# A change to a kernel

A Trainium2 kernel in raw Bass. Each change is traced through the code before it is run; then its result is given, and at the end why.

## The inputs

From the reference program:

~~~python
D_MODEL = 1024
BATCH = 1
SEQ = 256
DEPTH = 2
MEM_LEN = 256
GROUP_WIDTH = D_MODEL // 2
D_MIX = 3 * GROUP_WIDTH
MOBA_HEAD_DIM = 64
MOBA_HEADS = GROUP_WIDTH // MOBA_HEAD_DIM
MOBA_BLOCK = 256
MOBA_TOPK = 3
MOBA_Q_CHUNK = 16
HGRN_HEAD_DIM = 128
HGRN_HEADS = GROUP_WIDTH // HGRN_HEAD_DIM
HGRN_CHUNK = 64
MEM_HEAD_DIM = 128
MEM_HEADS = GROUP_WIDTH // MEM_HEAD_DIM
ROPE_THETA = 500000.0
ROPE_DIM = MOBA_HEAD_DIM // 4
NORM_EPS = 1e-6
IN_COLS = 3 * GROUP_WIDTH + 3 * GROUP_WIDTH + GROUP_WIDTH + D_MIX
CHUNK = 64
RMS_EPS = 1e-6
DN_HEADS = 4
DN_DK = 128
DN_DV = 128
DN_CONV = 4
DN_QKV = 2 * DN_HEADS * DN_DK + DN_HEADS * DN_DV
DN_VAL = DN_HEADS * DN_DV
RET_HEADS = 4
RET_DK = 128
RET_DV = 128
RET_QK = RET_HEADS * RET_DK
RET_VAL = RET_HEADS * RET_DV
ROPE_BASE = 10000.0
GN_EPS = 1e-5
POOL_WINDOWS = (2, 4, 8, 16)
POOL_GROUPS = 4
POOL_GROUP = 128
POOL_WIDTH = POOL_GROUPS * POOL_GROUP
N_BRANCH = 3
D_FF = -(-8 * D_MODEL // (3 * 256)) * 256
def setup_inputs(seed=0):
    out = dict(first_inputs(seed))
    for name, value in second_inputs(seed + 1).items():
        if name != "x":
            out[name + "_2"] = value
    return out
def setup_inputs(seed=0):
    import zlib
    import numpy as np
    out = dict(_drawn_inputs(seed))
    spreads = {}
    factors = {'moba_q_norm': 8.0,
     'moba_k_norm': 8.0,
     'hgrn_o_norm': 3.495,
     'mem_norm_g': 8.0,
     'mem_q_norm': 8.0,
     'mem_k_norm': 8.0,
     'hgrn_lb_logits': 3.122,
     'dn_out_norm_2': 3.759,
     'ret_out_norm_2': 3.28}
    for name, (base, spread) in spreads.items():
        noise = np.random.default_rng([zlib.crc32(name.encode()), seed]).standard_normal(out[name].shape)
        drawn = base * np.exp(spread * noise) if base else spread * noise
        out[name] = __import__('jax').numpy.asarray(drawn.astype(out[name].dtype))
    for name, factor in factors.items():
        out[name] = (out[name] * factor).astype(out[name].dtype)
    return out
~~~

## The kernel

This version passes the check below. Parts that the changes do not touch are left out, as marked.

~~~python
import numpy as np
import concourse.bass as bass
from concourse import mybir
from contextlib import ExitStack
P = 128
S = 256
TT = S // P
D = 1024
KD = D // P
DEPTH = 2
G = D // 2
MEM = 256
# ... lines 13 to 20 left out
SLOTS = 4
# ... lines 22 to 113 left out
GROUPS_2 = [("RQ", KD), ("RK", KD), ("Q", KD), ("K", KD), ("V", KD), ("RV", KD), ("PU", KD), ("RG", KD), ("DZ", KD)] \
    + [(f"G{j}", KD) for j in (2, 3, 4, 5, 0)] + [(f"BP{j}", NH) for j in range(2)] + [(f"BR{j}", NH) for j in range(2)] \
    + [("G1", KD)] + [(f"BD{j}", NH) for j in range(2)] \
    + [("M0", KD), ("M1", KD)] + [(f"F{j}", KD) for j in range(FF_G)] + [("E0", KF), ("E1", KF)]
GROUPS = [(f"A{l}.{g}", k) for l in range(DEPTH) for g, k in GROUPS_1] + [(f"B{l}.{g}", k) for l in range(DEPTH) for g, k in GROUPS_2]
GROUP_NO = {g: n for n, (g, _) in enumerate(GROUPS)}
# ... lines 120 to 123 left out
COL_2.update({f"G{j}": 4616 + 512 * j for j in range(6)})
BA_COL = 2048
def weight_units():
    out = []
    for g, (_, k) in enumerate(GROUPS):
# ... lines 129 to 135 left out
UNITS = weight_units()
SPLIT_MIX = {f"B{l}.{g}" for l in range(DEPTH) for g in COL_2}
SPLIT_A = {f"A{l}.{g}" for l in range(DEPTH) for g, _ in GROUPS_1}
BRANCHES = {f"B{l}.B{b}{j}" for l in range(DEPTH) for b in "PRD" for j in range(2)}
RING_MIX = SPLIT_MIX | BRANCHES
SPLIT = SPLIT_A | RING_MIX | {f"B{l}.{g}" for l in range(DEPTH) for g in ["M0", "M1"] + [f"F{j}" for j in range(FF_G)] + ["E0", "E1"]}
MIX_HI = 2
MIX_UNITS = {l: [u for u, (g, _, _) in enumerate(UNITS) if GROUPS[g][0] in RING_MIX and GROUPS[g][0][1] == str(l)] for l in range(DEPTH)}
AHEAD = 2
PART_K = 2
PARTS = [(u, k, min(PART_K, nk - k)) for u, (g, _, nk) in enumerate(UNITS) if GROUPS[g][0] in SPLIT for k in range(0, nk, PART_K)]
def halves_until(u):
    return sum(-(-nk // PART_K) for _, _, nk in UNITS[:u + 1])
def parts_until(u):
    return sum(1 for v, _, _ in PARTS if v <= u)
# ... lines 151 to 154 left out
def last_unit(group):
    return max(u for u, (g, _, _) in enumerate(UNITS) if g == GROUP_NO[group])
def first_unit(group):
    return min(u for u, (g, _, _) in enumerate(UNITS) if g == GROUP_NO[group])
def mixer_program(nc, w, out):
    F = mybir.dt.float32
# ... lines 161 to 165 left out
    with ctx:
        def sb(name, shape, dt=F):
            return ctx.enter_context(nc.sbuf_tensor(name, shape, dt))
        def sem(name):
            return ctx.enter_context(nc.semaphore(name))
        wt = sb("wt", [P, SLOTS, UNIT_K, F32_COLS])
        wt_byte = nc.sbuf_base - 4 * SLOTS * UNIT_K * F32_COLS
# ... lines 173 to 175 left out
        x = sb("x", [P, TT, D])
# ... lines 177 to 204 left out
        def region(at, *shape):
            n = int(np.prod(shape))
            assert at + n <= ARENA
            v = arena[:, at:at + n]
            if len(shape) == 1:
                return v
            names = "abcd"[:len(shape)]
            return v.rearrange(f"p ({' '.join(names)}) -> p {' '.join(names)}",
                               **{c: s for c, s in zip(names[:-1], shape[:-1])})
        R1 = {g: 1024 * n for n, g in enumerate(["QH", "FH", "IH", "QA", "KA", "VA", "QM", "Z0", "Z1", "Z2", "KM", "VM"])}
# ... lines 215 to 222 left out
        a_QT, a_KT, a_S, a_PT, a_o, a_hi = take(2048), take(1024), take(3072), take(3072), take(1024), take(2048)
        assert at <= ARENA, at
        mem_hat = region(a_memh, TT, KD, P)
        mem_s = region(a_memT, TT, KD, P)
        dtmp, etmp = region(a_memT, NH, S), region(a_memT + 1024, NH, S)
        qs, ks, cum = region(a_qs, NH, S), region(a_ks, NH, S), region(a_B, NH, S)
        qmul = [region(a_qm + 512 * i, NH, P) for i in range(2)]
        kmul = [region(a_km + 512 * i, NH, P) for i in range(2)]
        ks_back = region(a_km + 1024, NH, P)
        flips, both_st = region(a_lo, 2 * P), region(a_lo + 2 * P, NH, P)
# ... lines 233 to 238 stand in the diff
        xs = region(a_S, TT, D)
        sq = region(R1["KA"], 2048)
        o_tmp = region(a_o, TT, G)
        km_sq, qm_sq, z_sig = region(R1["Z0"], 8, P), region(a_S, 8, P), region(R1["KM"], TT, G)
        qk_sq = region(R1["Z0"], 2048)
        names_2 = ["Q", "K", "V", "DZ", "RQ", "RK", "RV", "RG", "PU", "G0", "G1", "G2", "G3", "G4", "G5"]
# ... lines 245 to 267 left out
        g_mp, g_fp = region(b_e + 2048, D), region(b_gf, D)
        pw = region(b_pw, 4, P)
        late_turns = region(b_turn, 4 * P)
        def turn(n):
            v = early_turns[:, (n - 1) * P:n * P] if n < 3 else late_turns[:, (n - 3) * P:(n - 2) * P]
            return v[:, None, :].to_broadcast([P, NH, P])
        xs2 = region(b_e, TT, D)
# ... lines 275 to 279 left out
        wt_rest = nc.alloc_sbuf_tensor_at("wt_rest", [P, SLOTS, UNIT_K, F32_COLS], FR, offset=wt_byte)
        wt_hi = [part(f"wt_hi{i}", [b_x + 2048, b_c + 1024, b_ml, b_kt][i], UNIT_K, F32_COLS) for i in range(SLOTS)]
# ... lines 282 to 288 left out
        mem_hi, mem_rest = part("mem_hi", a_PT, TT, KD, P), part("mem_rest", a_memT, TT, KD, P)
# ... lines 290 to 297 left out
        mres = region(R2["Q"], TT, D)
# ... lines 299 to 301 left out
        sum_hi = [part(f"sum_hi{j}", R2[f"G{4 + j}"], TT, 4, P) for j in range(2)]
        sum_rest = [part(f"sum_rest{j}", R2[f"G{2 + j}"], TT, 4, P) for j in range(2)]
        def reg(blk, g):
            return region((R1 if blk == "A" else R2)[g], TT, F32_COLS)
        def heads(v, n=NH):
            return v.rearrange("p t (h d) -> p (t h) d", h=n)
        gp = ctx.enter_context(nc.psum_tensor("gp", [P, 4, F32_COLS], F))
# ... lines 309 to 314 stand in the diff
        step_read = [sem(f"step_read{i}") for i in range(4)]
        pow_asked, pow_given = sem("pow_asked"), sem("pow_given")
        v_chain, a_chain = sem("v_chain"), sem("a_chain")
        out_done = sem("out_done")
        w_rounded, w_split = sem("w_rounded"), sem("w_split")
        named = {}
        pow_widths = []
        def sig(name):
            if name not in named:
                named[name] = sem(name)
            return named[name]
        def computed(step):
            return step_done, STEP_NO[step] + 1
        def read_out(step):
            return step_read[STEP_NO[step] % 4], STEP_NO[step] // 4 + 1
        def bank(step, *dims):
            v = mp[:, STEP_NO[step] % 4]
            if len(dims) == 2:
                n = dims[0] * dims[1]
                return v[:, 0:n].rearrange("p (a b) -> p a b", a=dims[0])
            return v[:, 0:dims[0]] if dims else v
        def group_bank(group, t):
            return gp[:, 2 * (GROUP_NO[group] % 2) + t]
        def summed(group):
            return w_used, halves_until(last_unit(group))
        def part_used(u, k):
            return w_used, halves_until(u - 1) + k // PART_K + 1
        def taken(group):
            return group_read[GROUP_NO[group] % 2], GROUP_NO[group] // 2 + 1
        def mixer_index(u):
            name = GROUPS[UNITS[u][0]][0]
            return MIX_UNITS[int(name[1])].index(u) if name in RING_MIX else None
        def first_index(u):
            return u - first_unit(f"A{GROUPS[UNITS[u][0]][0][1]}.KM")
        def rounded_part(u):
            if u == last_unit(f"A{DEPTH - 1}.O1"):
                return final_hi
            if GROUPS[UNITS[u][0]][0] in SPLIT_A:
                return out_hi[u % 2] if first_index(u) in (24, 25, 28, 29) else first_hi[u % 2]
            i = mixer_index(u)
            if i is None:
                return wt_hi[u % SLOTS]
            return wt_hi[i] if MIX_HI <= i < 2 * MIX_HI else mix_hi[i % MIX_HI]
        def rows_of(group, k, t):
            n = group[3:]
            if group in SPLIT_A and n in ("KM", "VM"):
                return mem_hi[:, t, k, :], mem_rest[:, t, k, :]
# ... lines 362 to 375 left out
            if n[0] == "F":
# ... lines 377 to 382 left out
        def group_banks(group):
            b = 2 * (GROUP_NO[group] % 2)
            return gp[:, b:b + 2, :]
# ... lines 386 to 389 left out
        def col(name, l):
            r0, k = COL_A[name]
            return cols[:, r0 + l * k:r0 + (l + 1) * k]
        def next_units(name):
            return [first_unit(name) + i for i in range(SLOTS)]
# ... lines 395 to 397 left out
        def unit_loads(u):
            g, k0, nk = UNITS[u]
            name = GROUPS[g][0]
            l, n = int(name[1]), name[3:]
            def piece(src, c0, width=F32_COLS, to=0):
                return (wt[:, u % SLOTS, 0:nk, to:to + width],
                        src[l, k0 * P:(k0 + nk) * P, c0:c0 + width].rearrange("(k p) n -> p k n", p=P))
            if name[0] == "A":
                if n in ("KM", "VM"):
                    return [piece(w["w_mem_kv"], 0 if n == "KM" else G)]
                if n[0] == "O":
                    return [piece(w["w_out"], G * int(n[1]))]
                return [piece(w["w_in"], COL_1[n])]
            if n in COL_2:
                return [piece(w["w_in_2"], COL_2[n])]
            j = int(n[-1]) if n[0] != "F" else int(n[1:])
            if n[0] == "B":
                return [piece(w[{"P": "w_branch_pool_2", "R": "w_branch_ret_2", "D": "w_branch_dn_2"}[n[1]]], G * j)]
            if n[0] == "M":
                return [piece(w["w_out_2"], G * j)]
            if n[0] == "F":
                return [piece(w["ffn_gate_2"], 256 * j, 256), piece(w["ffn_up_2"], 256 * j, 256, 256)]
            return [piece(w["ffn_down_2"], G * j)]
        slot_total = [0] * SLOTS
        unit_value = []
        for u in range(len(UNITS)):
            slot_total[u % SLOTS] += 16 * len(unit_loads(u))
            unit_value.append(slot_total[u % SLOTS])
# ... lines 426 to 434 stand in the diff
                                      ("lb", "hgrn_lb_logits"), ("pool_scale", "pool_scale_2")):
                        r0, k = COL_A[name]
                        sp.dma_start(small[r0:r0 + DEPTH * k, 0:P], w[src].rearrange("l (k p) -> (l k) p", p=P)).then_inc(loaded["rows"], 16)
                    sp.dma_start(small[0:TAP_ROWS, P:2 * P], w["dn_conv_2"].rearrange("l w (k p) -> (l w k) p", p=P)).then_inc(loaded["rows_b"], 16)
                    for name, src in (("ret_g", "ret_out_norm_2"), ("do_g", "dn_out_norm_2"), ("mq_g", "mem_q_norm"), ("mk_g", "mem_k_norm"),
                                      ("ho_g", "hgrn_o_norm")):
                        r0, k = COL_B[name]
                        sp.dma_start(small[r0:r0 + DEPTH * k, P:2 * P], w[src].rearrange("l (k p) -> (l k) p", p=P)).then_inc(loaded["rows_b"], 16)
                if u == SLOTS:
                    for c0, c1 in ((P, CONST_AT["cos"][0]), (CONST_AT["ret_decay"][0], CONST_AT["inv_freq"][0])):
                        sp.dma_start(const[:, c0:c1], w["shape_constants"][:, c0:c1]).then_inc(loaded["const"], 16)
                    c0 = LATER_AT["lower"][0]
                    sp.dma_start(flips, w["shape_constants"][:, c0:c0 + 2 * P]).then_inc(loaded["flips"], 16)
                    sp.dma_start(pos[:, :], w["positions"][0].rearrange("(t p) -> p t", p=P), allow_slow_non_contiguous=True).then_inc(loaded["gain1"], 16)
                    sp.dma_start(C("inv_freq"), w["shape_constants"][:, CONST_AT["inv_freq"][0]:CONST_COLS]).then_inc(loaded["gain1"], 16)
                    for l in range(DEPTH):
                        for dst, src in ((g_qk[:, l, 0], "moba_q_norm"), (g_qk[:, l, 1], "moba_k_norm"), (a_log[:, l], "dn_A_log_2"),
                                         (dt_bias[:, l], "dn_dt_bias_2")):
                            sp.dma_start(dst, w[src][l:l + 1].to_broadcast([P, dst.shape[1]])).then_inc(loaded["gain1"], 16)
                        sp.dma_start(w_ba[:, l], w["w_in_2"][l, :, BA_COL:BA_COL + 8].rearrange("(k p) n -> p k n", p=P)).then_inc(loaded["ba"], 16)
                if u >= SLOTS:
                    sp.wait_ge(w_used, halves_until(u - SLOTS))
                if u == last_unit(f"A{DEPTH - 1}.O1") + SLOTS:
                    c0 = LATER_AT["lower"][0]
                    sp.dma_start(lower, w["shape_constants"][:, c0:c0 + P]).then_inc(loaded["lower"], 16)
                if u == last_unit(f"A{DEPTH - 1}.O1") + 2 * SLOTS + 1:
                    c0 = LATER_AT["turn"][0]
                    for dst, c1 in ((early_turns, c0), (late_turns, c0 + 2 * P)):
                        sp.dma_start(dst, w["shape_constants"][:, c1:c1 + dst.shape[1]]).then_inc(loaded["masks"], 16)
                if u == last_unit(f"A{DEPTH - 1}.O1") + 2 * SLOTS:
                    c0, c1 = CONST_AT["cos"][0], CONST_AT["ret_decay"][0]
                    sp.dma_start(const[:, c0:c1], w["shape_constants"][:, c0:c1]).then_inc(loaded["const2"], 16)
                for dst, src in unit_loads(u):
                    sp.dma_start(dst, src).then_inc(w_loaded[u % SLOTS], 16)
            for t in range(TT):
                sp.wait_ge(sig("x_tile"), 2 * (3 * DEPTH) - TT + t + 1)
                sp.dma_start(out[0, t * P:(t + 1) * P, :], x[:, t, :]).then_inc(out_done, 16)
            sp.wait_ge(out_done, 16 * TT)
        @block.tensor
        def _(pe):
# ... lines 475 to 490 left out
            def split_part(n, t_range, tile_ready=None):
                u, k1, nk = PARTS[n]
                g, k0, _ = UNITS[u]
                group = GROUPS[g][0]
                hi, rest = rounded_part(u), wt_rest[:, u % SLOTS]
# ... lines 496 to 506 left out
                else:
                    for t in t_range:
                        if tile_ready is not None:
                            pe.wait_ge(*tile_ready(t))
# ... lines 511 to 517 left out
            def split_units(group, count, halfway=None, tile_ready=None):
                for _ in range(count):
                    u = state["unit"]
                    g, k0, _ = UNITS[u]
                    assert GROUPS[g][0] == group
                    state["unit"] += 1
                    if k0 == k_ends(group)[0] and g >= 2:
                        pe.wait_ge(group_read[g % 2], g // 2)
                    for n in range(parts_until(u - 1), parts_until(u)):
                        if halfway is not None and n > parts_until(u - 1):
                            halfway()
                        split_part(n, range(TT), tile_ready).then_inc(w_used, 1)
            def split_tail(count, between={}, signal=True, banks_of=None):
                first = state["unit"]
                state["unit"] += count
                for t in range(TT):
                    for u in range(first, first + count):
                        g, k0, _ = UNITS[u]
# ... lines 536 to 559 left out
            def rows_first(prefix, n):
                tile_taken(prefix, 0)
                def banks_of(g):
                    if n == DEPTH:
                        return sig("x_tile"), 2 * (n - 1) + 1
                    return sig("tile0_read"), 2 * (n - DEPTH - 1) + 1 + g - GROUP_NO[GROUPS[UNITS[state["unit"] - SLOTS][0]][0]]
                split_tail(SLOTS, {(0, 3): lambda: tile_transposes(prefix, n, 1), (1, 0): lambda: tile_taken(prefix, 1)}, signal=False, banks_of=banks_of)
            def x_transposes(names, src, n):
                for i in range(4):
# ... lines 569 to 581 stand in the diff
                begin("colB", (loaded["rows_b"], 16 * (1 + len(COL_B))))
# ... lines 583 to 593 stand in the diff
                split_units(s("FH"), 2)
                for t in range(TT):
                    transposes(s(f"kmT{t}"), [reg("A", "KM")[:, t, P * j:P * j + P] for j in range(4)], (sig("km_normed"), l + 1))
                for g in ("QH", "IH"):
                    split_units(s(g), 2)
                def hg_quad(step, keys, queries):
                    for h in range(NH):
# ... lines 601 to 610 left out
                def flip_values():
                    begin(s("ihr"), (loaded["flips"], 16))
# ... lines 613 to 619 left out
                km3 = reg("A", "KM").rearrange("p t (h m) -> p t h m", h=NH)
# ... lines 621 to 682 left out
                for src, n in (("QA", "qaT"), ("KA", "kaT")):
                    for t in range(TT):
                        transposes(s(f"{n}{t}"), [reg("A", src)[:, t, P * j:P * j + P] for j in range(4)], (sig("qk_rotated"), l + 1))
# ... lines 686 to 712 left out
            for l in range(DEPTH):
# ... lines 714 to 802 left out
                def pool_mix():
                    for i in range(2):
                        begin(s(f"py{i}"), read_out(s(f"pm{i}")), (loaded["early"], 16 * (l + 1)))
# ... lines 806 to 860 left out
                def sum_transposes(j):
                    for t in range(TT):
                        transposes(s(f"yT{2 * j + t}"), [reg("B", f"G{2 + j}")[:, t, P * q:P * q + P] for q in range(4)],
# ... lines 864 to 872 left out
                split_tail(SLOTS, {(0, 1): lambda: sum_transposes(1), (0, 2): lambda: sums_taken(1),
                                   (1, 2, "halfway"): lambda: tile_transposes(s("fT"), DEPTH + 2 * l + 1, 0)})
                rows_first(s("fT"), DEPTH + 2 * l + 1)
                def hid_transposes(j):
                    transposes(s(f"fh{j}"), [sg[:, j % 2, t, P * c:P * c + P] for c in range(2) for t in range(TT)], group_in(f"F{j}"))
# ... lines 878 to 881 left out
                for j in range(3, FF_G):
                    split_units(s(f"F{j}"), 1)
                    hid_transposes(j - 1)
                    split_units(s(f"F{j}"), 1)
# ... lines 886 to 891 left out
                split_units(s("E1"), -(-KF // UNIT_K) - SLOTS)
                split_tail(SLOTS, {(1, 2, "halfway"): lambda: tile_transposes(f"B{l + 1}.xT", DEPTH + 2 * l + 2, 0)} if l + 1 < DEPTH else {})
            assert state["unit"] == len(UNITS) and state["step"] == len(STEPS)
        @block.scalar
        def _(act):
# ... lines 897 to 901 left out
            def move(name, func=ACT.Copy, dst=None):
                act.wait_ge(*summed(name))
                dst = reg(name[0], name[3:]) if dst is None else dst
                nc.scalar.activation(dst, group_banks(name), func).then_inc(group_read[GROUP_NO[name] % 2], 1)
            def move_memory(name):
                act.wait_ge(*summed(name))
                for t in range(TT):
                    ins = nc.scalar.activation(reg("A", name[3:])[:, t], group_bank(name, t), ACT.Copy, scale=small[:, 504 + t:505 + t])
                ins.then_inc(group_read[GROUP_NO[name] % 2], 1)
            rounded = [0]
# ... lines 912 to 918 stand in the diff
                    elif GROUPS[UNITS[u][0]][0] in SPLIT_A:
                        n = first_index(u)
                        if n in (24, 25):
                            act.wait_ge(*computed(f"A{GROUPS[UNITS[u][0]][0][1]}.hg8"))
                        elif n > 25 or (u > n and n < 2):
                            act.wait_ge(*part_used(u - 4, k))
                        elif u >= 2:
                            act.wait_ge(*part_used(u - 2, k))
                    elif i is not None and i >= MIX_HI:
                        mixer = MIX_UNITS[int(GROUPS[UNITS[u][0]][0][1])]
                        if i < 2 * MIX_HI:
                            act.wait_ge(w_used, halves_until(mixer[0] - 1))
                        else:
                            act.wait_ge(*part_used(mixer[i - 2 * MIX_HI if i < 3 * MIX_HI else i - MIX_HI], k))
                    nc.scalar.activation(rounded_part(u)[:, k:k + nk, :], wt[:, u % SLOTS, k:k + nk, :], ACT.Copy)\
                        .then_inc(w_rounded, 1)
                    rounded[0] += 1
            def x_square(n, t, junk):
                if n > 0:
                    act.wait_ge(sig("x_tile"), 2 * (n - 1) + t + 1)
# ... lines 939 to 948 stand in the diff
                ins = nc.scalar.activation(region(R1["Z0"], TT, D)[:, t], region(a_S, TT, D)[:, t], ACT.Square, accum_out=small[:, 364 + t:365 + t])
            ins.then_inc(sig("mem_squared"), 1)
            for l in range(DEPTH):
                s = lambda n: f"A{l}.{n}"
                def round_until(i):
                    round_weights(parts_until(first_unit(s("KM")) + i))
                def evacuate(step, dst, src, scale=1.0):
                    act.wait_ge(*computed(s(step)))
                    nc.scalar.activation(dst, src, ACT.Copy, scale=scale).then_inc(step_read[STEP_NO[s(step)] % 4], 1)
                def y_rounded(j):
                    for t in range(TT):
                        act.wait_ge(*computed(s(f"yT{2 * j + t}")))
                        scale = 1.0 if j != 1 else col_b("ho_g", l)
                        nc.scalar.activation(gated_hi[j][:, t], bank(s(f"yT{2 * j + t}"), 4, P), ACT.Copy, scale=scale).then_inc(sig("y_rounded"), 1)
                def gate_sigmoid(j):
                    act.wait_ge(*taken(s(f"Z{j}")))
                    if j == 2:
                        act.wait_ge(*computed(s("ms3")))
# ... lines 967 to 992 left out
                                                       bias=small[:, 400 + 4 * t + h:401 + 4 * t + h],
                                                       accum_out=small[:, 408 + 4 * t + h:409 + 4 * t + h])
                        ins.then_inc(step_read[STEP_NO[s(f"ms{h}")] % 4], 1)
                if l == 0:
                    act.wait_ge(loaded["x"], 16)
                for t in range(TT):
# ... lines 999 to 1005 stand in the diff
                round_until(2)
                round_until(3)
                for t in range(TT):
                    act.wait_ge(*read_out(s(f"xT{2 * t}")))
                    act.wait_ge(*read_out(s(f"xT{2 * t + 1}")))
                    nc.scalar.activation(first_hT_hi[:, t], hT[:, t], ACT.Copy).then_inc(sig("first_rounded"), 1)
                act.wait_ge(sig("mem_rstd"), 1)
                move_memory(s("KM"))
                act.wait_ge(*taken(s("KM")))
                nc.scalar.activation(km_sq, heads(reg("A", "KM")), ACT.Square).then_inc(sig("km_squared"), 1)
# ... lines 1016 to 1024 left out
                move(s("FH"), dst=cum.rearrange("p (b c) s -> p b (c s)", b=2))
                round_until(7)
                round_weights(parts_until(first_unit(s("KM")) + 8) - 1)
# ... lines 1028 to 1032 left out
                for t in range(TT):
                    evacuate(f"kmT{t}", reg("A", "KM")[:, t, :], bank(s(f"kmT{t}")), small[:, 508 + l:509 + l])
# ... lines 1035 to 1069 left out
                for t in range(TT):
                    st = s(f"qaT{t}")
                    act.wait_ge(*computed(st))
# ... lines 1073 to 1078 left out
                for t in range(TT):
                    act.wait_ge(*computed(s(f"hgo{t}")))
                    nc.scalar.activation(region(a_B, TT, G)[:, t], bank(s(f"hgo{t}")), ACT.Square).then_inc(sig("ho_squared"), 1)
# ... lines 1082 to 1095 left out
                if l + 1 < DEPTH:
                    act.wait_ge(*computed(s("oa1")))
                    for t in range(TT):
                        act.wait_ge(sig("mem_gained"), 4 + t + 1)
                        nc.scalar.activation(mem_hi[:, t], mem_s[:, t], ACT.Copy).then_inc(sig("mem_rounded"), 1)
# ... lines 1101 to 1107 left out
            def h_round(prefix, gain, t, dst):
                for i in (2 * t, 2 * t + 1):
                    st = f"{prefix}{i}"
                    act.wait_ge(*computed(st))
                    for k in range(4):
                        ins = nc.scalar.activation(dst[:, t, 4 * (i % 2) + k, :], bank(st, 4, P)[:, k, :], ACT.Copy,
                                                   scale=gain[:, 4 * (i % 2) + k:4 * (i % 2) + k + 1])
                    ins.then_inc(sig("h_rounded"), 1)
            for l in range(DEPTH):
                s = lambda n: f"B{l}.{n}"
                def next_rows(t, n, upcoming, rows_out):
                    if t == 1 and upcoming:
                        round_weights(parts_until(upcoming[2]) - 1)
# ... lines 1121 to 1151 left out
                def evacuate(step, dst, src, scale=1.0):
                    act.wait_ge(*computed(s(step)))
                    nc.scalar.activation(dst, src, ACT.Copy, scale=scale).then_inc(step_read[STEP_NO[s(step)] % 4], 1)
# ... lines 1155 to 1183 left out
                act.dma_start(pw, w["pool_w_2"][l].rearrange("g c d -> c g d")).then_inc(loaded["early"], 16)
                act.dma_start(g_fp, w["ffn_post_norm_2"][l:l + 1].to_broadcast([P, D])).then_inc(loaded["late"], 16)
                round_until(13)
                for j, g in enumerate("QKV"):
                    for t in range(TT):
                        st = s(f"bT{j}{t}")
                        act.wait_ge(*computed(st))
# ... lines 1191 to 1202 left out
                for n, g in enumerate(("DZ", "G2", "G3", "G4", "G5", "G0", None)):
# ... lines 1204 to 1207 left out
                    if g is not None:
                        move(s(g), ACT.Sigmoid if g[0] == "G" else ACT.Copy)
                    if n == 0:
                        act.wait_ge(*taken(s("RG")))
                        nc.scalar.activation(region(b_x, TT, G), reg("B", "RG"), ACT.Sigmoid).then_inc(sig("out_sig"), 1)
                        act.wait_ge(*taken(s("DZ")))
                        nc.scalar.activation(region(b_x + 1024, TT, G), reg("B", "DZ"), ACT.Sigmoid).then_inc(sig("out_sig"), 1)
# ... lines 1215 to 1223 left out
                    if n == 4:
                        for i in range(2):
                            act.wait_ge(*computed(s(f"py{i}")))
                            for q in range(2):
                                ins = nc.scalar.activation(po_hi[:, 2 * i + q, :], bank(s(f"py{i}"), 2, S)[:, q, :], ACT.Copy,
                                                           scale=col("pool_scale", l)[:, 2 * i + q:2 * i + q + 1])
                            ins.then_inc(sig("po_rounded"), 1)
                def round_retention(t):
                    act.wait_ge(*computed(s(f"oT_r{t}")))
# ... lines 1233 to 1236 left out
                act.dma_start(g_mp, w["mix_post_norm_2"][l:l + 1].to_broadcast([P, D])).then_inc(loaded["late"], 16)
# ... lines 1238 to 1246 left out
                for t in range(TT):
                    act.wait_ge(*computed(s(f"oT_d{t}")))
# ... lines 1249 to 1251 left out
                def round_sum(j):
                    for t in range(TT):
                        act.wait_ge(*computed(s(f"yT{2 * j + t}")))
# ... lines 1255 to 1259 left out
                result((s("M0"), s("M1")), DEPTH + 2 * l, next_units(s("F0")),
                       lambda t: h_round(s("fT"), col("ffn_pre", l), t, hT_hi))
                def turned(j):
                    act.wait_ge(*computed(s(f"fh{j}")))
                    nc.scalar.activation(hid_hi[:, j], bank(s(f"fh{j}"), 2, S), ACT.Copy).then_inc(sig("turned"), 1)
                for j in range(FF_G):
                    round_weights(parts_until(last_unit(s(f"F{j}")) + AHEAD))
                    if j > 1:
                        turned(j - 2)
                    act.wait_ge(*summed(s(f"F{j}")))
                    gate = group_banks(s(f"F{j}"))[:, :, 0:S]
# ... lines 1271 to 1273 left out
                round_weights(parts_until(last_unit(s("E1"))))
                if l + 1 < DEPTH:
                    result((s("E0"), s("E1")), DEPTH + 2 * l + 1, next_units(f"B{l + 1}.RQ"),
                           lambda t: h_round(f"B{l + 1}.xT", col("mix_pre", l + 1), t, mix_hT_hi))
# ... lines 1278 to 1280 left out
        def _(dve):
# ... lines 1282 to 1289 left out
            def mul(o, i0, i1):
                return nc.vector.tensor_tensor(o, i0, i1, ALU.mult)
            def add(o, i0, i1):
                return nc.vector.tensor_tensor(o, i0, i1, ALU.add)
            def sub(o, i0, i1):
                return nc.vector.tensor_tensor(o, i0, i1, ALU.subtract)
            def ask(src, n, scale, eps, at=0):
                pow_widths.append((at, n))
                nc.vector.tensor_scalar(rs_in[:, at:at + n], src, scale, eps, ALU.mult, ALU.add).then_inc(pow_asked, 1)
                return len(pow_widths), at, n
            def given(asked):
                count, at, n = asked
                dve.wait_ge(pow_given, count)
                return rs_out[:, at:at + n]
            def rstd(src, n, scale, eps):
                return given(ask(src, n, scale, eps))
            halved = [0]
            def weight_rests(count):
                while halved[0] < count:
                    u, k, nk = PARTS[halved[0]]
                    dve.wait_ge(w_rounded, halved[0] + 1)
                    sub(wt_rest[:, u % SLOTS, k:k + nk, :], wt[:, u % SLOTS, k:k + nk, :], rounded_part(u)[:, k:k + nk, :].bitcast(F))\
                        .then_inc(w_split, 1)
                    halved[0] += 1
            def over(v2, n, d):
                return v2[:, :, None].to_broadcast([P, n, d])
            def head_norm(vw, n, d, gain, scale, eps, tmp2):
                v(mul(tmp2, vw, vw))
                v(nc.vector.tensor_reduce(small[:, 420:420 + n], tmp2, X, ALU.add))
                r = rstd(small[:, 420:420 + n], n, scale, eps)
                v(mul(vw, vw, over(r, n, d)))
                if gain is not None:
                    v(mul(vw, vw, gain))
            def absolute(o, i):
# ... lines 1324 to 1344 stand in the diff
            copy(small[:, 504:506], r).then_inc(sig("mem_rstd"), 1)
            def rotation_angles():
                dve.wait_ge(loaded["ident"], 16)
                dve.wait_ge(loaded["gain1"], 16 * (2 + 4 * DEPTH))
                pf, ang, turns = small[:, 288:290], small[:, 304:320].rearrange("p (t j) -> p t j", t=2), small[:, 352:360]
                an = small[:, 304:320]
                red, co, tr = small[:, 320:336], small[:, 336:352], small[:, 440:456]
                v(nc.vector.tensor_scalar(pf, pos[:, :], 1.0, None, ALU.mult))
                v(mul(ang, pf[:, :, None].to_broadcast([P, 2, ROT]), C("inv_freq")[:, None, :].to_broadcast([P, 2, ROT])))
# ... lines 1354 to 1361 left out
            def zeros():
                dve.wait_ge(sig("rot_ready"), 1)
                v(copy(rot[:, :, 2:4, :], rot[:, :, 0:2, :]))
                dve.wait_ge(loaded["const"], 16 * 2)
                dve.wait_ge(loaded["ba"], 16 * DEPTH)
                v(copy(w_ba_parts[:, :, :, 0:8], w_ba[:, :, :, :]))
                sub(w_ba_parts[:, :, :, 8:16], w_ba[:, :, :, :], w_ba_parts[:, :, :, 0:8].bitcast(F)).then_inc(sig("ba_split"), 1)
            def normed_T(step, src_gain, dst):
                dve.wait_ge(*computed(step))
                evac(mul(dst, bank(step, 4, P), src_gain[:, :, None].to_broadcast([P, 4, P])), step)
            def norm_tile(n, t, dst, meanwhile=None):
                dve.wait_ge(sig("x_sq"), 2 * n + t + 1)
                asked = ask(small[:, 360 + t:361 + t], 1, 1.0 / D, 1e-6)
# ... lines 1375 to 1377 left out
                nc.vector.tensor_scalar(dst[:, t], x[:, t], r[:, 0:1], None, ALU.mult).then_inc(sig("x_normed"), 1)
            rows_split = [0]
            def h_rest(prefix, gain, t, hi, rest):
                for i in (2 * t, 2 * t + 1):
# ... lines 1382 to 1384 left out
                    for k in range(4):
                        c = 4 * (i % 2) + k
                        ins = nc.vector.scalar_tensor_tensor(rest[:, t, c, :], bank(st, 4, P)[:, k, :], gain[:, c:c + 1],
                                                             hi[:, t, c, :].bitcast(F), ALU.mult, ALU.subtract)
                    evac(ins, st)
            def next_rows(t, n, upcoming, rows_out):
                if t == 1 and upcoming:
                    weight_rests(parts_until(upcoming[2]) - 1)
                if n < 3 * DEPTH:
                    norm_tile(n, t, xs2, (lambda: weight_rests(parts_until(upcoming[2]))) if t == 1 and upcoming else None)
                if upcoming and t == 0:
                    rows_out(t)
                    weight_rests(parts_until(upcoming[0]))
                elif upcoming:
                    weight_rests(parts_until(upcoming[3]))
                    rows_out(t)
            def scale_memory(l):
                for t in range(TT):
                    mul(mem_s[:, t], mem_hat[:, t], col("mem_norm_g", l)[:, :, None].to_broadcast([P, KD, P])).then_inc(sig("mem_gained"), 1)
            def memory_rests():
                for t in range(TT):
                    dve.wait_ge(sig("mem_rounded"), 4 + t + 1)
                    sub(mem_rest[:, t], mem_s[:, t], mem_hi[:, t].bitcast(F)).then_inc(sig("mem_scaled"), TT)
            for l in range(DEPTH):
                s = lambda n: f"A{l}.{n}"
                def rests_until(i):
                    weight_rests(parts_until(first_unit(s("KM")) + i))
# ... lines 1412 to 1414 left out
                if l == 0:
                    for t in range(TT):
                        norm_tile(0, t, xs)
                    dve.wait_ge(*computed("colA"))
                    evac(copy(cols[:, 16:COL_A_ROWS], bank("colA", COL_A_ROWS)[:, 16:COL_A_ROWS]), "colA")
                    dve.wait_ge(*computed("colB"))
# ... lines 1421 to 1426 left out
                for i in range(4):
                    t, q = divmod(i, 2)
                    normed_T(s(f"xT{i}"), col("norm_g", l)[:, 4 * q:4 * q + 4], hT[:, t, 4 * q:4 * q + 4, :])
                for t in range(TT):
                    dve.wait_ge(sig("first_rounded"), TT * l + t + 1)
                    sub(first_hT_rest[:, t], hT[:, t], first_hT_hi[:, t].bitcast(F)).then_inc(sig("first_split"), 1)
                rests_until(3)
                dve.wait_ge(sig("km_squared"), l + 1)
                km = heads(reg("A", "KM"))
# ... lines 1436 to 1446 left out
                if l == 0:
                    zeros()
                    dd, e = small[:, 480:488], small[:, 488:496]
                    v(sub(dd[:, 0:4], col("lb", 1), col("lb", 0)))
                    v(sub(dd[:, 4:8], col("lb", 0), col("lb", 1)))
# ... lines 1452 to 1455 left out
                weight_rests(parts_until(first_unit(s("KM")) + 8) - 1)
                dve.wait_ge(sig("hg_ln"), l + 1)
                v(nc.vector.scalar_tensor_tensor(etmp, cum, 0.0, dtmp, ALU.min, ALU.subtract))
                if l > 0:
                    v(add(etmp, etmp, lbs[:, 4:8][:, :, None].to_broadcast([P, NH, S])))
# ... lines 1461 to 1477 left out
                def diff(n):
                    m = 2 ** (n - 1)
                    ends = cum.rearrange("p h (c i) -> p h c i", i=64)[:, :, :, 63:64].rearrange("p h c o -> p h (c o)")
                    if n <= 6:
                        b = cum.rearrange("p h (b m) -> p (h b) m", m=2 * m)
                        dv = dtmp.rearrange("p h (b m) -> p (h b) m", m=2 * m)
                        sub(dv, b, b[:, :, m - 1:m].to_broadcast([P, 1024 // (2 * m), 2 * m])).then_inc(sig("hg_diff"), 1)
                    else:
                        c4 = cum.rearrange("p h (c i) -> p (h c) i", i=64)
                        d4 = dtmp.rearrange("p h (c i) -> p (h c) i", i=64)
                        if n == 7:
                            v(copy(d4[:, 1::2, :], c4[:, 1::2, :]))
                            sub(d4[:, 0::2, :], c4[:, 0::2, :], c4[:, 0::2, 63:64].to_broadcast([P, 8, 64])).then_inc(sig("hg_diff"), 1)
                        else:
# ... lines 1492 to 1498 left out
                            sub(d5[:, :, 0, :], c5[:, :, 0, :], two.to_broadcast([P, NH, 64])).then_inc(sig("hg_diff"), 1)
# ... lines 1500 to 1517 left out
                def collect(n):
                    st = s(f"hg{n}")
                    dve.wait_ge(*computed(st))
# ... lines 1521 to 1526 left out
                def collect_tile(t):
                    dst = hst[:, 0] if t == 0 else hst[:, 1, :, ::-1]
                    v(nc.vector.copy_predicated(dst, over_heads(upper if t == 0 else first_lower), both_st))
                    st = s(f"hg0_{t}")
                    dve.wait_ge(*computed(st))
                    evac(nc.vector.copy_predicated(dst, over_heads(ident), bank(st, NH, P)), st)
                def attn_scores(h0):
                    for h in range(h0, h0 + 4):
                        dve.wait_ge(*computed(s(f"sc{h}")))
# ... lines 1536 to 1562 left out
                if l == 0:
                    dve.wait_ge(loaded["flips"], 16)
# ... lines 1565 to 1590 left out
                for h in range(NH):
                    dve.wait_ge(*computed(s(f"ms{h}")))
# ... lines 1593 to 1611 left out
                for t in range(TT):
                    st = s(f"om{t}")
                    dve.wait_ge(*computed(st))
# ... lines 1615 to 1639 left out
                for t in range(TT):
                    st = s(f"oa{t}")
                    dve.wait_ge(*computed(st))
# ... lines 1643 to 1677 left out
            for l in range(DEPTH):
# ... lines 1679 to 1682 left out
                def add_result(names, gain, n, upcoming=(), rows_out=None):
# ... lines 1684 to 1688 left out
                    def squared(count):
                        dve.wait_ge(sig("res_sq"), 4 * border + count)
# ... lines 1691 to 1727 left out
                def silu(j):
                    dve.wait_ge(sig("conv_sig"), 3 * l + j + 1)
                    src, sg3, dst = (z[:, 4 * j:4 * j + 4, :] for z in (cT3, e3, conv))
# ... lines 1731 to 1735 left out
                dve.wait_ge(*computed(s("ba")))
# ... lines 1737 to 1739 left out
                dve.wait_ge(*computed(s("bat")))
# ... lines 1741 to 1752 left out
                copy(gbc, gates[:, :, None].to_broadcast([P, 8, P])).then_inc(sig("gates_ready"), 1)
# ... lines 1754 to 1756 left out
                dve.wait_ge(*computed(s("cg")))
                v(copy(small[:, 56:64], bank(s("cg"))[:, 0:8]))
                evac(sub(small[:, 64:72], bank(s("cg"))[:, 8:16], small[:, 56:64]), s("cg"))
                dve.wait_ge(*computed(s("gb0")))
                evac(sub(decay[:, 0], bank(s("gb0"), NH, P), over(small[:, 56:60], NH, P)), s("gb0"))
                dve.wait_ge(*computed(s("gb1")))
# ... lines 1763 to 1801 left out
                dve.wait_ge(loaded["masks"], 16 * 2)
# ... lines 1803 to 1806 left out
                for t, dst in enumerate((both_m, late_m)):
                    dve.wait_ge(*computed(s(f"mm{t}")))
# ... lines 1809 to 1811 left out
                for t in range(TT):
                    dve.wait_ge(*computed(s(f"at{t}")))
# ... lines 1814 to 1818 left out
                dve.wait_ge(*computed(s("mi")))
# ... lines 1820 to 1823 left out
                for n in range(len(LEVELS)):
                    if n > 1:
                        st = s(f"T{n}")
                        dve.wait_ge(*computed(st))
                        evac(mul(left_inv, bank(st, NH, P), turn(n)), st)
                    rests_until(17 + 2 * n)
                    if n > 0:
                        st = s(f"Z{n}")
                        dve.wait_ge(*computed(st))
# ... lines 1833 to 1836 left out
                        else:
                            for t in range(TT):
                                mul(invT[:, t], both_inv, upper_lower[:, t][:, None, :].to_broadcast([P, NH, P])).then_inc(sig("inverse"), 1)
                    if n < 6:
                        rests_until(18 + 2 * n)
                    if n == 0:
                        dve.wait_ge(loaded["const2"], 16)
# ... lines 1844 to 1860 left out
                    if n == 2:
                        for i, dst in enumerate((rst[:, 0], rst[:, 1], rst_late[:, :, :])):
                            dve.wait_ge(*computed(s(f"rs{i}")))
# ... lines 1864 to 1884 left out
                def gate_pool(j):
                    n = s(f"BP{j}")
                    dve.wait_ge(*summed(n))
                    dve.wait_ge(*group_in(f"G{2 + j}"))
                    gt = reg("B", f"G{2 + j}")
                    mul(gt, gt, group_banks(n)).then_inc(group_read[GROUP_NO[n] % 2], 1)
                def add_branch(b, g0, j):
                    n = s(f"{b}{j}")
                    dve.wait_ge(*group_in(f"G{g0 + j}"))
# ... lines 1894 to 1943 left out
                dve.wait_ge(loaded["late"], 16 * 2 * (l + 1))
# ... lines 1945 to 1968 left out
        def _(pool):
# ... lines 1970 to 1994 left out
~~~

## The check

Each version is built for the chip and then run in the instruction-level simulator with its race detector on. The run must end, and the outputs must be finite and agree with the reference within bounds. A version can fail by a data race, a semaphore race, a deadlock, NaN or inf, wrong values, a read of memory that it has not written, or a refusal by the build. The simulator fills memory that was never written with NaN and refuses most reads of bytes that still belong to an earlier tile. The race detector takes semaphore waits and drains, with what follows from them, as order. Queue order serves between TensorE's matmuls and transposes, except in the row-tile case below; on another engine it does not order a compute instruction's write after an earlier compute instruction's read, whatever the distance. It also counts as data races, when nothing orders them, two engines on one PSUM bank and 32-partition quadrant, reads included; two matmuls from different row tiles of one tiling mode into one bank and quadrant; and two Pool instructions in which different Q7 cores both read or both write the same 16 partitions, the cores being counted from each operand's start partition. A wait on an engine's compute instruction covers its earlier compute instructions. Most reads of SBUF or PSUM bytes last written under another tensor's name are refused, padding included.

## Change 1, to the kernel above

~~~diff
--- before.py
+++ after.py
@@ -233,6 +233,7 @@
         first_lower, flip = flips[:, 0:P], flips[:, P:2 * P]
         hst, hst_off = region(a_st, TT, NH, P), region(a_sto, NH, P)
         restart = region(a_rm, 1024)
+        idle_tile = region(a_o, P)
         QT, KT = region(a_QT, NH_A, S), region(a_KT, 4, S)
         sco, prT = region(a_S, NH_A, 384), region(a_PT, NH_A, 384)
         msc, mprT = region(a_S, NH, TT, MEM), region(a_PT, NH, 4, P)
@@ -309,6 +310,7 @@
         mp = ctx.enter_context(nc.psum_tensor("mp", [P, 4, F32_COLS], F))
         loaded = {n: sem("loaded_" + n) for n in ("ident", "const", "const2", "gain0", "rows", "rows_b", "x", "mem0", "mem1", "gain1", "early", "late", "ba", "flips", "lower", "masks")}
         w_loaded = [sem(f"w_loaded{i}") for i in range(SLOTS)]
+        first_part = sem("first_part")
         w_used = sem("w_used")
         group_read = [sem(f"group_read{i}") for i in range(2)]
         step_done = sem("step_done")
@@ -426,9 +428,13 @@
         @block.sync
         def _(sp):
             sp.dma_start(const[:, 0:P], w["shape_constants"][:, 0:P]).then_inc(loaded["ident"], 16)
-            for t in range(TT):
-                sp.dma_start(region(a_S, TT, D)[:, t], w["mem"][0, t * P:(t + 1) * P, :]).then_inc(loaded[f"mem{t}"], 16)
-            for u in range(len(UNITS)):
+            for q in range(2):
+                sp.dma_start(region(a_S, TT, D)[:, :, G * q:G * q + G], w["mem"][0][:, G * q:G * q + G].rearrange("(t p) d -> p t d", p=P))\
+                    .then_inc(loaded[f"mem{q}"], 16)
+                (dst, src), = unit_loads(0)
+                sp.dma_start(dst[:, PART_K * q:PART_K * q + PART_K], src[:, PART_K * q:PART_K * q + PART_K])\
+                    .then_inc(first_part if q == 0 else w_loaded[0], 16)
+            for u in range(1, len(UNITS)):
                 if u == 2:
                     sp.dma_start(x[:, :, :], w["x"][0].rearrange("(t p) d -> p t d", p=P)).then_inc(loaded["x"], 16)
                     for name, src in (("norm_g", "norm_g"), ("mix_pre", "mix_pre_norm_2"), ("ffn_pre", "ffn_pre_norm_2"),
@@ -569,13 +575,19 @@
                     t, q = divmod(i, 2)
                     transposes(names(i), [src[:, t, (4 * q + j) * P:(4 * q + j + 1) * P] for j in range(4)],
                                (sig("x_normed"), 2 * n + t + 1))
+            def keep_clock(count):
+                for _ in range(count):
+                    nc.tensor.matmul(gp[:, 3, 0:P], idle_tile, idle_tile, start=True, stop=True)
+            pe.wait_ge(sig("idle_tile"), 1)
+            keep_clock(4)
             pe.wait_ge(loaded["ident"], 16)
             begin("colM", (loaded["gain0"], 16))
             end(nc.tensor.transpose(bank("colM")[:, 0:16], small[0:16, 0:P], ident[0:16, 0:16]))
+            keep_clock(4)
             for i in range(4):
-                t, q = divmod(i, 2)
+                q, t = divmod(i, 2)
                 transposes(f"memT{i}", [region(a_S, TT, D)[:, t, (4 * q + j) * P:(4 * q + j + 1) * P] for j in range(4)],
-                           (loaded[f"mem{t}"], 16))
+                           (loaded[f"mem{q}"], 16))
             def columns():
                 begin("colA", (loaded["rows"], 16 * 5))
                 end(nc.tensor.transpose(bank("colA")[:, 0:COL_A_ROWS], small[0:COL_A_ROWS, 0:P], ident[0:COL_A_ROWS, 0:COL_A_ROWS]))
@@ -583,11 +595,11 @@
                 end(nc.tensor.transpose(bank("colB")[:, 0:COL_B_ROWS], small[0:COL_B_ROWS, P:2 * P], ident[0:COL_B_ROWS, 0:COL_B_ROWS]))
             for l in range(DEPTH):
                 s = lambda n: f"A{l}.{n}"
-                split_units(s("KM"), 1, tile_ready=lambda t: (sig("mem_scaled"), 4 * l + TT * (t + 1)))
+                split_units(s("KM"), 1, tile_ready=lambda t: (sig("mem_scaled"), t + 1 if l == 0 else 4 * l + TT * (t + 1)))
                 if l == 0:
                     columns()
                     pe.wait_ge(sig("cleared"), 1)
-                split_units(s("KM"), 1)
+                split_units(s("KM"), 1, tile_ready=lambda t: (sig("mem_scaled"), 4 * l + TT + t + 1 if l == 0 else 4 * l + 4))
                 x_transposes(lambda i: s(f"xT{i}"), xs, l)
                 split_units(s("VM"), 2)
                 pe.wait_ge(sig("first_split"), TT * (l + 1))
@@ -912,7 +924,7 @@
             def round_weights(count):
                 while rounded[0] < count:
                     u, k, nk = PARTS[rounded[0]]
-                    act.wait_ge(w_loaded[u % SLOTS], unit_value[u])
+                    act.wait_ge(*((first_part, 16) if u == 0 and k == 0 else (w_loaded[u % SLOTS], unit_value[u])))
                     i = mixer_index(u)
                     if u == last_unit(f"A{DEPTH - 1}.O1"):
                         act.wait_ge(*summed(f"A{DEPTH - 1}.Z0"))
@@ -939,10 +951,12 @@
                 nc.scalar.activation(junk, x[:, t, :], ACT.Square, accum_out=small[:, 360 + t:361 + t]).then_inc(sig("x_sq"), 1)
             act.dma_start(small[0:16, 0:P], w["mem_norm_g"].rearrange("l (k p) -> (l k) p", p=P)).then_inc(loaded["gain0"], 16)
             for i in range(4):
-                t, q = divmod(i, 2)
+                q, t = divmod(i, 2)
                 act.wait_ge(sig("mem_gained"), i + 1)
-                if i == 3:
+                if i == 1:
                     round_weights(1)
+                if i == 2:
+                    round_weights(2)
                 nc.scalar.activation(mem_hi[:, t, 4 * q:4 * q + 4, :], mem_s[:, t, 4 * q:4 * q + 4, :], ACT.Copy).then_inc(sig("mem_rounded"), 1)
             round_weights(parts_until(1))
             for t in range(TT):
@@ -999,7 +1013,7 @@
                     x_square(l, t, sq[:, t * D:(t + 1) * D])
                 if l == 0:
                     for i in range(4):
-                        t, q = divmod(i, 2)
+                        q, t = divmod(i, 2)
                         nc.scalar.activation(mem_hat[:, t, 4 * q:4 * q + 4, :], bank(f"memT{i}", 4, P), ACT.Copy)\
                             .then_inc(step_read[STEP_NO[f"memT{i}"] % 4], 1)
                     act.wait_ge(sig("cleared"), 1)
@@ -1324,21 +1338,21 @@
                 return nc.vector.scalar_tensor_tensor(o, i, -1.0, i, ALU.mult, ALU.max)
             def copy(o, i):
                 return nc.vector.tensor_copy(o, i)
+            nc.vector.memset(idle_tile, 0.0).then_inc(sig("idle_tile"), 1)
             v(nc.vector.memset(minus_half[:, :], -0.5))
             dve.wait_ge(*computed("colM"))
             evac(copy(cols[:, 0:16], bank("colM", 16)), "colM")
-            for i in range(4):
-                t, q = divmod(i, 2)
-                dve.wait_ge(*computed(f"memT{i}"))
-                mul(mem_s[:, t, 4 * q:4 * q + 4, :], bank(f"memT{i}", 4, P),
-                    col("mem_norm_g", 0)[:, 4 * q:4 * q + 4][:, :, None].to_broadcast([P, 4, P])).then_inc(sig("mem_gained"), 1)
-            for i in range(4):
-                t, q = divmod(i, 2)
-                if i == 2:
-                    weight_rests(1)
-                dve.wait_ge(sig("mem_rounded"), i + 1)
-                sub(mem_rest[:, t, 4 * q:4 * q + 4, :], mem_s[:, t, 4 * q:4 * q + 4, :], mem_hi[:, t, 4 * q:4 * q + 4, :].bitcast(F))\
-                    .then_inc(sig("mem_scaled"), 1)
+            for q in range(2):
+                for t in range(TT):
+                    dve.wait_ge(*computed(f"memT{TT * q + t}"))
+                    mul(mem_s[:, t, 4 * q:4 * q + 4, :], bank(f"memT{TT * q + t}", 4, P),
+                        col("mem_norm_g", 0)[:, 4 * q:4 * q + 4][:, :, None].to_broadcast([P, 4, P])).then_inc(sig("mem_gained"), 1)
+                for t in range(TT):
+                    dve.wait_ge(sig("mem_rounded"), TT * q + t + 1)
+                    sub(mem_rest[:, t, 4 * q:4 * q + 4, :], mem_s[:, t, 4 * q:4 * q + 4, :], mem_hi[:, t, 4 * q:4 * q + 4, :].bitcast(F))\
+                        .then_inc(sig("mem_scaled"), 1)
+                    if q == 0:
+                        weight_rests(t + 1)
             weight_rests(parts_until(1))
             dve.wait_ge(sig("mem_squared"), 1)
             r = rstd(small[:, 364:366], 2, 1.0 / D, 1e-6)
~~~

### Trace

1. The diff, hunk by hunk.
 - `idle_tile = region(a_o, P)`: new view of 128 float32 columns of the arena.
 - `first_part`: new semaphore.
 - SP: the two `mem` loads become column halves, each signalling `mem0` or `mem1`. Unit 0 is loaded as two DMAs on `first_part` and `w_loaded[0]`. The unit loop starts at 1.
 - PE: `keep_clock` writes `gp[:, 3, 0:P]` from `idle_tile`. The `memT{i}` index map is swapped to `q, t`. The two KM units get new `mem_scaled` thresholds.
 - ACT: `round_weights` waits on `first_part` for unit 0, k 0. The `mem_hi` loop has swapped indices, with `round_weights(1)` at i 1 and `round_weights(2)` at i 2. The `mem_hat` copy is swapped too.
 - DVE: memset of `idle_tile`. The gain and rest loops are merged into one loop over q, with `weight_rests(t + 1)` inside q 0.

2. SP loads. `(dst, src), = unit_loads(0)` unpacks a one-element list, since A0.KM takes the branch returning `[piece(w["w_mem_kv"], ...)]`. KD is 8 and two `split_units(s("KM"), 1)` calls cover KM, so unit 0 has four k tiles. The q slices are 0:2 and 2:4, which cover it. `unit_value[0]` is 16, and the q 1 DMA gives `w_loaded[0]` exactly 16. Unit 4 adds 16 after `sp.wait_ge(w_used, halves_until(0))`, which is 2. That wait follows the use of both parts, so each of the early DMAs has landed. No increments mix on `w_loaded[0]`. No printed condition names u 0, so starting at 1 drops nothing seen.

3. Mem halves. Does anyone read a whole row with only one half landed? PE's `memT0` and `memT1` (q 0, t 0 and 1) read columns 0:512 after `loaded["mem0"]`. `memT2` and `memT3` read 512:1024 after `loaded["mem1"]`. ACT's Square reads whole rows after its loop waited for `mem_gained` 4, which follows `memT3` and therefore both loads. The waits are for the full 16, which the Trainium skill's DMA page requires as proof of landing. This closes.

4. `idle_tile`. The DVE memset increments `idle_tile`, and `pe.wait_ge(sig("idle_tile"), 1)` precedes both calls. The operands are [128,128] float32 in SBUF and the output is 128 float32 columns of one PSUM bank, which is within the one-bank limit. Bank 3 of `gp` belongs to odd groups at t 1. VM's later matmuls there come from the same PE queue, full-array, so queue order serves. VM's first write uses its own start flag, in lines left out. Later writers of `a_o` act long after, through chains partly left out; nothing printed writes it at start-up.

5. PE thresholds. At l 0, the first KM unit waits for 1 at t 0 and 2 at t 1. The new DVE order makes those q 0, t 0 and q 0, t 1, which are k 0 to 3 of each tile. The second unit waits for 3 and 4, the q 1 halves. At l 1, `memory_rests` adds TT each time from 4, giving 6 and 8. The first unit asks 6 and 8, the second asks 8. The counts agree.

6. The merged DVE loop against the ACT loop. Can each wait be met? Here are the lines, in order.
 DVE, q 0: `mul` for `memT0` gives `mem_gained` 1, and `mul` for `memT1` gives 2. Then t 0: wait `mem_rounded` 1, sub, `mem_scaled` 1, `weight_rests(1)`. Then t 1: wait `mem_rounded` 2, sub, `mem_scaled` 2, `weight_rests(2)`. Only then does q 1 begin, whose first `mul` gives `mem_gained` 3.
 ACT: i 0 waits `mem_gained` 1 and gives `mem_rounded` 1. i 1 waits `mem_gained` 2, runs `round_weights(1)` (needs `first_part` 16, gives `w_rounded` 1), then gives `mem_rounded` 2. i 2 first executes `act.wait_ge(sig("mem_gained"), i + 1)`, a wait for 3, and `if i == 2: round_weights(2)` stands after it.

7. Values at that point. DVE has passed `weight_rests(1)` with `halved[0]` at 1. `weight_rests(2)` takes `PARTS[1]`, which is (0, 2, 2) because A0.KM is in `SPLIT_A` and so in `SPLIT`. It issues `dve.wait_ge(w_rounded, halved[0] + 1)`, a wait for 2. `w_rounded` is 1. The only printed increment is `.then_inc(w_rounded, 1)` in `round_weights` on ACT, and ACT's second is behind its wait for `mem_gained` 3. `mem_gained` is 2, and its third increment sits on DVE behind the wait for `w_rounded` 2.

8. Could another source break the ring? `mem_gained` is otherwise raised by `scale_memory`, also on DVE and later in its program. ACT lines 897 to 901 are left out, but they precede `rounded = [0]` and the definition of `round_weights`. `round_weights(1)` stops at `rounded[0]` 1 by `while rounded[0] < count`, so i 1 cannot round the second part. Each engine's program passes its waits in order, so neither wait can be skipped. The earlier arrangement had all four gains before any rest, so ACT never needed one of these four behind a rest; the merge creates the dependence.

9. Remaining places, briefly. PSUM: `memT3` is step 4 if `colM` is step 0 and the four follow it, and would reuse bank 0 after the `evac` of `colM`. `mem_hat` at `memT{i}` uses the same q, t map as PE and DVE. In the in-place rest, `mem_rest` overwrites the part of `mem_s` that ACT already rounded, guarded by `mem_rounded`. No earlier conflict shows up before the stall.

10. Weighing. The ring of step 7 is met on every schedule, within the first microseconds: DVE waits for `w_rounded` 2, and ACT waits for `mem_gained` 3. PE then waits for `w_split` and `mem_scaled` values, and SP for `w_used`. The other new accesses close or lie after the stall. The forecast is a deadlock.

Verdict before the run: it deadlocks (chance of passing: 2 in 100).

### Result

The version deadlocked.

~~~text
DeadlockException: Deadlock detected!
simulate(): machine quiescent with 29 timeline(s) still parked — deadlock:
  core 0 I-10590: parked on SemWait { wait: SyncWait { sync_type: semaphore, id: 134, ant_name: Some("w_rounded"), wait_mode: sem_ge_imm, wait_value: Some(2), wait_reg: None }, receive_overhead_ns: 7 }
  core 0 I-126: parked on SemWait { wait: SyncWait { sync_type: semaphore, id: 121, ant_name: Some("w_used"), wait_mode: sem_ge_imm, wait_value: Some(2), wait_reg: None }, receive_overhead_ns: 0 }
  core 0 I-13123: parked on SemWait { wait: SyncWait { sync_type: semaphore, id: 129, ant_name: Some("pow_asked"), wait_mode: sem_ge_imm, wait_value: Some(1), wait_reg: None }, receive_overhead_ns: 35 }
[cut]
~~~

## Trying a fix

Step 7 found it. The first printed line, `w_rounded` with wait value 2, is DVE's `weight_rests(2)`; ACT raises it only behind its wait for `mem_gained` 3. SP's `w_used` 2 follows. `round_weights(2)` must precede that wait, since it needs only `w_loaded[0]`. The list is cut.

~~~diff
--- before.py
+++ after.py
@@ -953,9 +953,9 @@
             for i in range(4):
                 q, t = divmod(i, 2)
+                if i == 2:
+                    round_weights(2)
                 act.wait_ge(sig("mem_gained"), i + 1)
                 if i == 1:
                     round_weights(1)
-                if i == 2:
-                    round_weights(2)
                 nc.scalar.activation(mem_hi[:, t, 4 * q:4 * q + 4, :], mem_s[:, t, 4 * q:4 * q + 4, :], ACT.Copy).then_inc(sig("mem_rounded"), 1)
             round_weights(parts_until(1))
~~~

ACT now rounds part 1 after `mem_rounded` 2, waiting only for `w_loaded[0]` 16, which SP issues without a wait. `w_rounded` reaches 2, DVE passes `weight_rests(2)` and gives `mem_gained` 3. The order of parts and all totals stay the same. The remaining risk is a second fault behind the stall: an alias of `idle_tile` or of the rounded weights in a left-out line, or a race around the new loads. The printed chains show none. Chance of passing: 84 in 100.

The patched version passed the check.

The pass confirms that the ring was the fault and that none was hidden behind it that the check can see; the patched version was not run on a chip. The patch cures it. It adds no wait and keeps every part of the change: `round_weights(2)` already stood before the i 2 rounding. Calling `weight_rests(2)` on DVE after the q 1 gains would be another place to mend (not run), so the try's "must precede that wait" is too strong.

## Why change 1 failed

The rule comes from the code: each engine meets its waits in program order, so an increment cannot stand behind a wait that needs it through another engine. Before the change, all four gains stood ahead of any rest on DVE, so none of these four `mem_gained` increments waited for `w_rounded`. A chip would hang as well (not run); the Trainium skill's "Debugging Trainium Hangs" names unsatisfiable semaphore waits as a usual cause.

The trace in hindsight. Steps 6 and 7 decided it, with step 8 excluding another source. In step 5, 1 and 2, then 3 and 4 at l 0, and 6 and 8, then 8 at l 1, also hold. Step 10's "PE then waits for `w_split` and `mem_scaled` values" is half false: `mem_scaled` had already reached 2, enough for unit 0, so PE does not wait for it at the stall. That PE waits for `w_split` rests on left-out lines of `split_part`. Step 4 leaned on left-out lines for VM's start flag and the later writers of `a_o`. The patched version keeps `idle_tile`, the split loads and the thresholds, so the check accepts those.

To carry over. When loops on one engine are merged or reordered, list each engine's waits and increments in program order, and check that no wait stands ahead of an increment that the partner engine needs before it can satisfy that wait. Test the exact place of a helper call relative to the wait in the same loop trip.
